# A change to a kernel

A Trainium2 kernel in raw Bass. Each change is traced through the code before it is run; then its result is given, and at the end why.

## The inputs

From the reference program:

~~~python
D_MODEL = 1024
BATCH = 1
SEQ = 512
DEPTH = 1
DEC_BATCH = 8
DEC_SEQ = 8
PAST_LEN = 4096
PAGE_SIZE = 128
M_HEADS = 4
M_DK = D_MODEL // 8
M_DV = D_MODEL // M_HEADS
G_HEADS = 4
G_DK = D_MODEL // 8
G_DV = D_MODEL // G_HEADS
G_RANK = 16
G_TAU = 16.0
D_FF = 2688
CONV_W = 3
PLE_DIM = 256
CHUNK = 64
EPS = 1e-6
MQK_W = M_HEADS * M_DK
MV_W = M_HEADS * M_DV
GK_W = G_HEADS * G_DK
GV_W = G_HEADS * G_DV
IN_SIZES = [MQK_W, MQK_W, MV_W, M_HEADS, M_HEADS, MV_W,
            GK_W, GK_W, GV_W, G_RANK, GV_W,
            D_MODEL, D_MODEL]
N_IN = sum(IN_SIZES)
SPLIT_IDX = [int(v) for v in np.cumsum(IN_SIZES)[:-1]]
kernel_name = "mlstm_gla_gated_hybrid_step"
_drawn_inputs = setup_inputs
def setup_inputs(seed: int = 0) -> dict:
    key = jax.random.key(seed)
    ks = iter(jax.random.split(key, 40))
    def nrm(shape, scale):
        return jax.random.normal(next(ks), shape, jnp.float32) * scale
    def gain(shape):
        return 1.0 + nrm(shape, 0.05)
    d = {}
    d['x_prompt'] = nrm((BATCH, SEQ, D_MODEL), 1.0)
    d['x_sample'] = nrm((DEC_BATCH, DEC_SEQ, D_MODEL), 1.0)
    d['state_mlstm_C'] = nrm((DEPTH, DEC_BATCH, M_HEADS, M_DK, M_DV), 0.05)
    d['state_mlstm_n'] = nrm((DEPTH, DEC_BATCH, M_HEADS, M_DK), 0.5)
    d['state_mlstm_m'] = nrm((DEPTH, DEC_BATCH, M_HEADS), 1.0)
    d['state_gla_S'] = nrm((DEPTH, DEC_BATCH, G_HEADS, G_DK, G_DV), 0.1)
    d['state_ffn_conv'] = nrm((DEPTH, DEC_BATCH, CONV_W - 1, D_FF), 1.0)
    d['p_prompt'] = nrm((DEPTH, BATCH, SEQ, PLE_DIM), 1.0)
    d['p_sample'] = nrm((DEPTH, DEC_BATCH, DEC_SEQ, PLE_DIM), 1.0)
    d['norm_mix_g'] = gain((DEPTH, D_MODEL))
    d['w_in'] = nrm((DEPTH, D_MODEL, N_IN), D_MODEL ** -0.5)
    d['b_mi'] = nrm((DEPTH, M_HEADS), 0.1)
    d['b_mf'] = jnp.linspace(3.0, 6.0, M_HEADS, dtype=jnp.float32)[None, :] + nrm((DEPTH, M_HEADS), 0.1)
    d['g_mnorm'] = gain((DEPTH, MV_W))
    d['w_lr2'] = nrm((DEPTH, G_RANK, GK_W), G_RANK ** -0.5)
    d['b_lr2'] = nrm((DEPTH, GK_W), 0.1)
    d['g_gnorm'] = gain((DEPTH, GV_W))
    d['w_pa'] = nrm((DEPTH, MV_W, D_MODEL), MV_W ** -0.5)
    d['w_pb'] = nrm((DEPTH, GV_W, D_MODEL), GV_W ** -0.5)
    d['w_o'] = nrm((DEPTH, D_MODEL, D_MODEL), 0.5 * D_MODEL ** -0.5)
    d['norm_ffn_g'] = gain((DEPTH, D_MODEL))
    d['w_up'] = nrm((DEPTH, D_MODEL, 2 * D_FF), D_MODEL ** -0.5)
    d['conv_w'] = nrm((DEPTH, CONV_W, D_FF), CONV_W ** -0.5)
    d['conv_b'] = nrm((DEPTH, D_FF), 0.02)
    d['w_down'] = nrm((DEPTH, D_FF, D_MODEL), 0.5 * D_FF ** -0.5)
    d['norm_ple_g'] = gain((DEPTH, D_MODEL))
    d['w_ple_gate'] = nrm((DEPTH, D_MODEL, D_MODEL), D_MODEL ** -0.5)
    d['w_ple_proj'] = nrm((DEPTH, PLE_DIM, D_MODEL), 0.5 * PLE_DIM ** -0.5)
    d['final_norm_g'] = gain((D_MODEL,))
    return d
def setup_inputs(seed=0):
    import zlib
    import numpy as np
    out = dict(_drawn_inputs(seed))
    spreads = {}
    factors = {'g_mnorm': 7.476, 'g_gnorm': 6.989, 'conv_b': 8.0, 'norm_ple_g': 133.857}
    for name, (base, spread) in spreads.items():
        noise = np.random.default_rng([zlib.crc32(name.encode()), seed]).standard_normal(out[name].shape)
        drawn = base * np.exp(spread * noise) if base else spread * noise
        out[name] = __import__('jax').numpy.asarray(drawn.astype(out[name].dtype))
    for name, factor in factors.items():
        out[name] = (out[name] * factor).astype(out[name].dtype)
    return out
~~~

## The kernel

This version passes the check below. Parts that the changes do not touch are left out, as marked.

~~~python
from contextlib import ExitStack
import numpy as np
import concourse.bass as bass
from concourse import mybir
F32 = mybir.dt.float32
F32R = mybir.dt.float32r
I8 = mybir.dt.int8
ALU = mybir.AluOpType
ACT = mybir.ActivationFunctionType
P = 128
D = 1024
KT = D // P
TP, NB, LS = 512, 8, 8
TS = NB * LS
T = TP + TS
HALF = T // 2
EARLY = 6
H = 4
DK, DV = 128, 256
L = 128
NC = TP // L
FF = 2688
FT = FF // P
PLE = 256
PK = PLE // P
RANK = 16
TAU = 16.0
EPS = 1e-6
NY_POOL = 3
NGT = 4
WARM_PRODUCTS = 15
IDLE_PRODUCTS = 7
V_BY_VECTOR = {"mv": (1, 3), "gv": (0, 1, 3)}
UW = 2048
NORM_MIX, NORM_M, NORM_G, NORM_FFN, NORM_PLE, NORM_OUT = range(6)
PROMPT_LEVELS = [64, 32, 16, 8, 4, 2, 1]
SAMPLE_LEVELS = [4, 2, 1]
ZMO, ZGG, ZGA, ZGB = 0, 8, 16, 24
def chunk_span(c):
    return (c * L, L) if c < NC else (TP, TS)
def plan():
# ... lines 42 to 48 left out
    sched = [("norm_in",)]
    def lo(u):
        if u >= 1 and u + 1 < len(units) and units[u + 1] != ("pgate", 4):
            sched.append(("lo", u + 1))
    def unit(kind, i, after=None, before=()):
        u = at[(kind, i)]
        sched.append(("unit", u))
        late = {"mv": 1, "gv": 1, "up": -1, "down": -1, "pproj": 4, "pgate": -1}.get(kind, 0)
        halves = kind == "pgate" and u + 1 < len(units) and units[u + 1] != ("pgate", 4)
        if late < 0 and kind != "pgate":
            lo(u)
        sched.extend(before)
        for n in range(2 if kind == "pgate" else len(tiles_of(kind, i))):
            sched.append(("tile", u, n))
            if halves and n == 0:
                sched.append(("lo_half", u + 1, 0))
            ahead = n == late and (kind, i) in (("gb", 3), ("pa", 3))
            if ahead:
                lo(u)
            sched.extend((after or {}).get(n, ()))
            if n == late and not ahead:
                lo(u)
    def units_of(kind, n, after):
        for i in range(n):
            unit(kind, i, {0: after.get(2 * i, ()), 1: after.get(2 * i + 1, ())})
# ... lines 74 to 86 left out
    def lpre(c, g):
        return [("lsub", c, g), ("lmul", c, g)]
    def gpre(c):
        return [("gpre", c), ("lsub", c, 0), ("gmul", c), ("lmul", c, 0)]
# ... lines 91 to 112 left out
    units_of("pb", 4, {})
    units_of("wo", 4, {})
    for i in range(FT):
        unit("up", i, before=(("rsum", 1), ("rspread", 1)) if i == 0 else ())
    for i in range(2 * KT):
        unit("down", i)
    unit("pproj", 0, {KT - 2: [("rsum", 2)]}, )
    out = {11: [("rsum", 3)], 13: [("rspread", 3), ("yout", 0)], 14: [("yout", 1), ("yout", 2)],
           15: [("yout", n) for n in range(3, 5)]}
    for i in range(4):
        unit("pgate", i, {n: out.get(2 * i + n, ()) for n in range(2)}, before=(("rspread", 2),) if i == 0 else ())
    for i in (2, 3):
        for n in (2, 3):
            g = 2 * i + n + 2
# ... lines 127 to 129 left out
            sched.append(("split", at[("pgate", 4)]))
    for i in (4, 5):
        unit("pgate", i, {n: out.get(2 * i + 4 + n, ()) for n in range(2)}, before=(("rroot", 3),) if i == 4 else ())
    sched += [("rsum", 4), ("rspread", 4)]
    return units, sched
MID = {("mq", 1, 0): {4: ("rspread", 0)},
       ("up", 0, 0): {KT - 1: ("rsum", 1)}, ("up", 0, 1): {4: ("rspread", 1)},
       ("pgate", 0, 0): {KT: ("rspread", 2)}}
SPANS = [(2 * L, T), (0, 2 * L)]
X_PIECES = [(0, 1), (1, 2), (2, 4), (4, 6), (6, 8)]
SECOND_HALF = {1: 1, 3: 2, 5: 3, 13: 5}
PLE_ORDER = [(0, n) for n in range(KT)] + [(1, (n + 4) % KT) for n in range(KT)]
def chunks_of(n):
    return {3: (2, 3, 4), 4: (0, 1)}.get(n, tuple(range(NC + 1)))
def levels_of(c, g):
    return (PROMPT_LEVELS if c < NC else SAMPLE_LEVELS)[2 * g:2 * g + 2]
# ... lines 146 to 156 left out
                                       4: (12, 13), 5: (14, 15)}[i]]
    return [(kind, 2 * i), (kind, 2 * i + 1)]
def aux_jobs(stage):
    if stage[0] in ("rsum", "gkt"):
        return 1 + (stage[0] == "gkt")
    if stage[0] in ("rspread", "bt", "la", "misc"):
        return 1 if stage == ("rspread", 3) else 2
    if stage[0] == "rows":
        return 3 if stage[1] == 3 else 0
    if stage[0] == "m1":
        return 4
    if stage[0] in ("m2", "gout"):
        return 2 * H
    if stage[0] == "lev":
        return len(levels_of(*stage[1:]))
    if stage[0] in ("hout", "hk"):
        return 1 if stage[0] == "hout" else 4
    return 0
def build(nc, ins, outs):
    units, sched = plan()
    tile_at, job_at, nt, nj = {}, {}, 0, 0
    bank_of, use_of, bank0 = [], [], 0
# ... lines 179 to 186 left out
        job_at[s] = nj
# ... lines 188 to 194 left out
    zs = nc.dram_tensor("gate_scratch", [32, P, T], F32).ap()
    hs = nc.dram_tensor("residual_scratch", [KT, P, T], F32).ap()
    with ExitStack() as ctx:
        base = 16512
        where = [base]
        def at(name, shape, dt, offset):
            return nc.alloc_sbuf_tensor_at(name, shape, dt, offset=offset)
        def put(name, shape, dt=F32):
            n = int(np.prod(shape[1:])) * (1 if dt == I8 else 4)
            t = at(name, shape, dt, where[0])
            where[0] += (n + 31) // 32 * 32
            return t
        ident = put("ident", [P, P])
        ones = put("ones", [P, P])
        cmask = put("cmask", [P, 8, P // 2], I8)
        NMASK = where[0]
# ... lines 211 to 223 left out
        CONVST = where[0]
        convst = put("convst", [P, FT, NB, 2])
        stat = put("stat", [P, 3, NC + 1])
        wraw = put("wraw", [P, 2, UW])
        whi = put("whi", [P, 2, UW], F32R)
        wlo = put("wlo", [P, 2, UW], F32R)
        X = where[0]
# ... lines 231 to 233 left out
        VM = X + 36864
        vm = at("vm", [P, NC + 1, H, DV + 1], F32, VM)
        xT = at("xT", fm, F32, VM)
        VG = VM + 20576
# ... lines 238 to 245 left out
        QM = VG + 20480
# ... lines 247 to 258 left out
        QG = QM + 18432
# ... lines 260 to 266 left out
        ST = QG + 18432
        st = [at(f"st{i}", [P, NB, DV + 1], F32, ST + 8224 * i) for i in range(2)]
        gst = at("gst", [P, 2, H, DV], F32, ST + 8224)
        acc0 = at("acc0", [P, T], F32, ST)
        sq = at("sq", [P, 2, T], F32, ST + 2304)
# ... lines 272 to 278 left out
        QB = G0 + 8192
# ... lines 280 to 285 left out
        MK = QB + 6400 + 1056
# ... lines 287 to 290 left out
        rs = at("rs", [P, T], F32, MK + 4608)
        SM = MK + 6912
# ... lines 293 to 295 left out
        rscol = at("rscol", [P, NC + 1], F32, SM + 448)
# ... lines 297 to 300 left out
        both = [(at("both0", [P, 4, P], F32R, VG + 18432), 0), (at("both1", [P, 2, P], F32R, SM + 992), 4),
                (at("both2", [P, 2, P], F32R, CONVST), 6)]
# ... lines 303 to 316 left out
        FS = X + 36864 + 2 * FT * T * 4
        GW = 2 + TP + NB * (2 + LS)
        gbuf = at("gbuf", [P, GW], F32, FS)
        cv = at("cv", [P, GW], F32, FS + 2400)
        sg = at("sg", [P, GW], F32, FS + 4800)
        vrs = at("vrs", [P, T], F32, FS + 7200)
        af = at("af", [P, T], F32, FS + 9504)
        acc = at("acc", [P, T], F32, FS + 11808)
        sq2 = at("sq2", [P, T], F32, FS + 14112)
        rsv = at("rsv", [P, T], F32, FS + 16416)
        convout = at("convout", [P, FT, 2 + 2 * NB], F32, FS + 18720)
        sqp = [sq2, af]
# ... lines 329 to 338 left out
        ps = ctx.enter_context(nc.psum_tensor("ps", [P, 2, 2, 512], F32))
        aux = ctx.enter_context(nc.psum_tensor("aux", [P, 4, 512], F32))
        def sem(name):
            return ctx.enter_context(nc.semaphore(name))
        def sems(name, n):
            return [sem(f"{name}{i}") for i in range(n)]
# ... lines 345 to 358 left out
        aux_ready = sem("aux_ready")
        aux_free = sems("aux_free", 4)
# ... lines 361 to 363 left out
        ident_in = sem("ident_in")
# ... lines 365 to 376 left out
        ms_ready = sem("ms_ready")
        ms_root = sem("ms_root")
        rs_diag = sem("rs_diag")
        rs_ready = sem("rs_ready")
# ... lines 381 to 456 left out
        h3_sq = sem("h3_sq")
# ... lines 458 to 460 left out
        y_ready = sem("y_ready")
        y_out = sem("y_out")
        block = ctx.enter_context(nc.Block())
        def two(ap):
            return ap.rearrange("p (a b) -> p a b", a=2)
        def tile(t):
            return ps[:, t % 2, :, 0:HALF]
        def bcast(ap, n, where_):
            shape = list(ap.shape)
            return ap.unsqueeze(where_).broadcast_to(shape[:where_] + [n] + shape[where_:])
        def f32(ap):
            return ap.bitcast(F32)
        def pair_no(which, p):
            return 2 * (which == "g") + p
        ST_LOADED = [16, 80, 96, 160]
        def hm_of(x, k):
            return x[k // 4][:, k % 4, :]
        def both_of(k):
            x, k0 = both[0 if k < 4 else 1 if k < 6 else 2]
            return x[:, k - k0, :]
        def half_of(e):
            return slice(TS * e, TS * (e + 1))
        h_out_of, tn_need, copied, norms = {}, {}, 0, 0
        for s in sched:
            if s[0] in ("m2", "gout"):
                copied += H
# ... lines 487 to 493 left out
        def m1_no(c):
            return (c + 1) % (NC + 1)
        def pair_of(which):
            return (qt_s, ktok_s, att_s, kh_s, v2_s) if which == "m" else (qt, ktok, att, kh, v2)
        def xl_buffer(c, g, n):
            return (xl01[:, 0], xl01[:, 1], xl2[:, 0], xl3[:, 0])[2 * (g % 2) + n]
        @block.sync
        def _(sp):
            sp.dma_start(gains[:, :, :], ins["gains"]).then_inc(gains_in, 16)
            for u, (kind, i) in enumerate(units):
# ... lines 504 to 507 left out
                if (kind, i) == ("mv", 2):
                    sp.wait_ge(aux_ready, job_at[("rows", 3)] + 3)
                    for h in range(H):
                        for k, x in enumerate((r1, ri)):
# ... lines 512 to 521 left out
                else:
# ... lines 523 to 538 left out
                    else:
                        sp.dma_start(wraw[:, s, :], ins[src][i % 4 if kind == "pgate" else i, :, :]).then_inc(raw_in[s], 16)
            for g, (a, n) in enumerate(PLE_ORDER[:KT + NY_POOL]):
                sp.wait_ge(yp_ready if a else y_ready, g - a * KT + 1)
                lo, hi = SPANS[a]
                sp.dma_start(outs["yT"][:, n, lo:hi], yt[:, n, lo:hi]).then_inc(y_out, 16)
        NCONST = 11 * 16
        def raw_count(u):
            return 16 * (u // 2 + 1)
        def width(u):
            kind, i = units[u]
            if kind == "down":
                return 11 * P if i % 2 == 0 else 10 * P
            return UW
        def used(eng, u):
            kind, i = units[u]
            if kind == "down" and i % 2 == 0:
                eng.wait_ge(half_done, i // 2 + 1)
            else:
                eng.wait_ge(tile_ready, tiles_until[u])
        @block.gpsimd
        def _(pool):
            pool.wait_ge(rs_ready, 5)
            lo, hi = SPANS[1]
            for k, (_, n) in enumerate(PLE_ORDER[KT:KT + NY_POOL]):
                pool.wait_ge(y_pre, k + 1)
                nc.gpsimd.tensor_tensor(yt[:, n, lo:hi], yt[:, n, lo:hi], rsv[:, lo:hi], ALU.mult)\
                    .then_inc(yp_ready, 1)
        @block.tensor
        def _(pe):
            def bank(j):
                if use_of[j] > 1:
                    pe.wait_ge(aux_free[bank_of[j]], use_of[j] - 1)
                return aux[:, bank_of[j], :]
            def slot(t):
                if t >= 2:
                    pe.wait_ge(tile_free[t % 2], t // 2)
            def rsum(n):
                if n == 4:
                    for _ in range(IDLE_PRODUCTS):
                        nc.tensor.matmul(ps[:, 0, 1, 0:P], ones[:, :], ones[:, :], start=True, stop=True)
                pe.wait_ge(sq_sum, n + 1)
                src, b = acc if n else acc0, bank(job_at[("rsum", n)])
                for c in chunks_of(n):
                    t0, ln = chunk_span(c)
                    mm = nc.tensor.matmul(b[0:ln, c:c + 1], src[:, t0:t0 + ln], ones[:, 0:1], start=True, stop=n < 4)
                    if n == 4:
                        if c == 0:
                            pe.wait_ge(h3_sq, 2 * KT)
                        mm = nc.tensor.matmul(b[0:ln, c:c + 1], sqp[(2 * KT - 1) % 2][:, t0:t0 + ln], ones[:, 0:1],
                                              start=False, stop=True)
                mm.then_inc(aux_ready, 1)
            def rspread(n):
                pe.wait_ge(rs_diag, n + 1)
                j, d = job_at[("rspread", n)], vrs if n else sq[:, 1]
                if n >= 3:
                    b, (lo, hi) = bank(j), SPANS[n - 3]
                    full = min(hi, TP)
                    mm = nc.tensor.matmul(b[:, 0:full - lo], ones[:, :], d[:, lo:full], start=True, stop=True)
                    if hi > TP:
                        mm = nc.tensor.matmul(b[:, TP - lo:hi - lo], ones[0:TS, :], d[0:TS, TP:], start=True, stop=True)
                    mm.then_inc(aux_ready, 1)
                    if n == 4:
                        nc.tensor.matmul(bank(j + 1)[:, 0:full - lo], ones[:, :], d[:, lo:full], start=True, stop=True)\
                            .then_inc(aux_ready, 1)
                    return
                nc.tensor.matmul(bank(j), ones[:, :], d[:, 0:TP], start=True, stop=True).then_inc(aux_ready, 1)
                nc.tensor.matmul(bank(j + 1)[:, 0:TS], ones[0:TS, :], d[0:TS, TP:], start=True, stop=True)\
                    .then_inc(aux_ready, 1)
            def rows_of(x):
                return lambda k: x[:, k, :]
            def mid_stage(s):
                (rsum if s[0] == "rsum" else rspread)(s[1])
            def product(t, blocks, hi, lo, s, start=True, stop=True, ready=None, mid={}, low_part=None):
                for n, (col, k) in enumerate(blocks):
                    if n in mid:
                        mid_stage(mid[n])
                    if ready:
                        for q, before in ready:
                            pe.wait_ge(q, before + k + 1)
                    first, last = start and n == 0, stop and n == len(blocks) - 1
                    wh, wl = whi[:, s, col:col + P], wlo[:, s, col:col + P]
# ... lines 621 to 638 left out
            def span_product(t, place, s, low_part, ready=None, mid={}):
                (lo, hi), m = SPANS[place[0]], place[1] % 2
                out = ps[:, t % 2, 0, 0:hi - lo]
                if low_part is None:
                    for k in range(KT):
                        for q, before in ready or ():
                            pe.wait_ge(q, before + k + 1)
                        col = (2 * k + m) * P
                        wh, wl = whi[:, s, col:col + P], wlo[:, s, col:col + P]
# ... lines 648 to 693 left out
            for s in sched:
# ... lines 695 to 790 left out
                            mm = nc.tensor.matmul(b[r, 0:HALF], misc_w[:, k, :], xT[:, k, a * HALF:(a + 1) * HALF],
                                                  start=k < 4, stop=k >= 4)
                        mm.then_inc(aux_ready, 1)
                elif s[0] == "rspread" and s[1] >= 3:
                    rspread(s[1])
                elif s[0] == "rows" and s[1] == 3:
                    pe.wait_ge(row_exp, 4)
                    pe.wait_ge(const_in, NCONST)
# ... lines 799 to 802 left out
                    b = bank(j + 1)
                    nc.tensor.transpose(b[0:TS, 0:P], rr[:, TP:T], ident[:, :]).then_inc(aux_ready, 1)
                    b = bank(j + 2)
                    n = NC + NB
# ... lines 807 to 947 left out
        def _(dve):
            V = nc.vector
            n_step = [0]
            def link(ins):
                n_step[0] += 1
                ins.then_inc(dve_step, 1)
                dve.wait_ge(dve_step, n_step[0])
            def job(j):
                dve.wait_ge(aux_ready, j + 1)
                return aux[:, bank_of[j], :]
            def free(ins, j):
                ins.then_inc(aux_free[bank_of[j]], 1)
            V.memset(ones[:, :], 1.0).then_inc(ones_set, 1)
            V.memset(reset[:, :], 1.0)
            V.memset(qb[:, :, :, :], 0.0)
            V.memset(stat[:, :, :], 1.0)
            V.memset(rscol[:, :], 1.0)
            link(V.memset(rowc[:, :, :], 0.0))
            V.memset(reset[:, 0:TP:L], 0.0)
            V.memset(reset[:, TP:T:LS], 0.0).then_inc(init_done, 1)
            dve.wait_ge(init_done, 1)
            lv = 0
            ng = {"gt": 0, "stg": 0, "tn": 0, "vs": 0}
            def lo_part(u):
                s, n = u % 2, width(u)
                dve.wait_ge(split_hi, u + 1)
                V.tensor_tensor(wlo[:, s, 0:n], wraw[:, s, 0:n], f32(whi[:, s, 0:n]), ALU.subtract)\
                    .then_inc(split_lo, 1)
            def lo_half(u, half):
                s, n = u % 2, width(u) // 2
                cols = slice(half * n, (half + 1) * n)
                dve.wait_ge(split_hi, u + 1)
                i = V.tensor_tensor(wlo[:, s, cols], wraw[:, s, cols], f32(whi[:, s, cols]), ALU.subtract)
                if half == 1:
                    i.then_inc(split_lo, 1)
            def rsum(n, j):
                ms, y, t = stat[:, 0, :], rscol[:, :] if n == 0 else stat[:, 1, :], stat[:, 2, :]
                b = job(j)
                c0, c1 = chunks_of(n)[0], min(chunks_of(n)[-1] + 1, NC)
                i = V.tensor_scalar(ms[:, c0:c1], b[:, c0:c1], 1.0 / D, EPS, ALU.mult, ALU.add)
                if NC in chunks_of(n):
                    for e in range(2):
                        i = V.tensor_scalar(ms[half_of(e), NC:], b[0:TS, NC:NC + 1], 1.0 / D, EPS, ALU.mult, ALU.add)
                free(i, j)
                dve.wait_ge(aux_free[bank_of[j]], use_of[j])
                dve.sem_inc(ms_ready, 1)
                if n != 3:
                    rroot(n)
            def rroot(n):
                ms, y, t = stat[:, 0, :], rscol[:, :] if n == 0 else stat[:, 1, :], stat[:, 2, :]
                c0, c1 = chunks_of(n)[0], min(chunks_of(n)[-1] + 1, NC)
                dve.wait_ge(ms_root, n + 1)
                link(V.reciprocal(y, y))
                link(V.scalar_tensor_tensor(t, y, -0.5, y, ALU.mult, ALU.mult))
                link(V.tensor_tensor(t, t, ms, ALU.mult))
                link(V.scalar_tensor_tensor(y, t, 1.5, y, ALU.add, ALU.mult))
                if n == 0:
                    dve.wait_ge(ident_in, 16)
                d = vrs if n else sq[:, 1]
                i = V.tensor_tensor(d[:, c0 * P:c1 * P].rearrange("p (c s) -> p c s", s=P),
                                    bcast(ident[:, :], c1 - c0, 1), bcast(y[:, c0:c1], P, 2), ALU.mult)
                if NC in chunks_of(n):
                    i = V.tensor_scalar(d[0:TS, TP:], ident[0:TS, 0:TS], y[0:TS, NC:NC + 1], None, ALU.mult)
                i.then_inc(rs_diag, 1)
            def rspread(n, j):
                out = rsv if n else rs
                if n >= 3:
                    lo, hi = SPANS[n - 3]
                    free(V.tensor_copy(out[:, lo:hi], job(j)[:, 0:hi - lo]), j)
                    dve.wait_ge(aux_free[bank_of[j]], use_of[j])
                    dve.sem_inc(rs_ready, 1)
                    return
                free(V.tensor_copy(out[:, 0:TP], job(j)), j)
                i = V.tensor_copy(out[:, TP:], job(j + 1)[:, 0:TS])
                free(i, j + 1)
                for a in range(2):
                    dve.wait_ge(aux_free[bank_of[j + a]], use_of[j + a])
                dve.sem_inc(rs_ready, 1)
            def split_lo_of(dst, src, hi, done):
                V.tensor_tensor(dst, src, f32(hi), ALU.subtract).then_inc(done, 1)
            def add_square(n, x):
                if n == 0:
                    link(V.tensor_tensor(acc[:, :], x, x, ALU.mult))
                else:
                    link(V.tensor_tensor(sq2[:, :], x, x, ALU.mult))
                    i = V.tensor_tensor(acc[:, :], acc[:, :], sq2[:, :], ALU.add)
                    if n == KT - 1:
                        i.then_inc(sq_sum, 1)
                    else:
                        link(i)
            def evac(kind, i, t):
# ... lines 1039 to 1047 left out
                elif kind in ("mo", "gg", "ga", "gb"):
                    k = ng["stg"]
                    ng["stg"] += 1
                    if k >= 2:
                        dve.wait_ge(stg_out[k % 2], 16 * (k // 2))
                    V.tensor_tensor(two(stg[:, k % 2, :]), full, two(rs[:, :]), ALU.mult).then_inc(fr, 1)
                elif kind == "pa":
                    g = gt_take()
                    V.tensor_tensor(two(merged[:, i, :]), full, two(gt[:, g % NGT, :]), ALU.mult).then_inc(fr, 1)
                    dve.wait_ge(fr, t // 2 + 1)
                    dve.sem_inc(gt_used, 1)
                elif kind == "pb":
# ... lines 1060 to 1062 left out
                    g = gt_take()
                    V.tensor_tensor(two(gt[:, g % NGT, :]), full, two(gt[:, g % NGT, :]), ALU.mult).then_inc(fr, 1)
                    dve.wait_ge(fr, t // 2 + 1)
                    link(V.tensor_tensor(merged[:, i, :], merged[:, i, :], gt[:, g % NGT, :], ALU.add))
# ... lines 1067 to 1153 left out
            def merge_ple(g):
                n, (lo, hi) = PLE_ORDER[g][1], SPANS[g // KT]
                x = sgp[:, g % 2, 0:hi - lo]
                if g == 0:
                    dve.wait_ge(pj_ready, KT // 2)
                dve.wait_ge(pg_sig, g + 1)
                link(V.tensor_tensor(x, x, pj[:, n, lo:hi], ALU.mult))
                V.tensor_tensor(h3[:, n, lo:hi], x, h2[:, n, lo:hi], ALU.add).then_inc(h3_new, 1)
# ... lines 1162 to 1174 left out
            def yout(n):
                lo, hi = SPANS[0]
                V.scalar_tensor_tensor(yt[:, n, lo:hi], h3[:, n, lo:hi], gains[:, NORM_OUT, n:n + 1],
                                       rsv[:, lo:hi], ALU.mult, ALU.mult).then_inc(y_ready, 1)
            def gt_take():
                k = ng["gt"]
                ng["gt"] += 1
                dve.wait_ge(gt_sig, k + 1)
                return k
            def tnorm(which, c):
# ... lines 1185 to 1188 left out
                S = [nsm[:, k, 0:hn] for k in range(6)]
# ... lines 1190 to 1207 left out
            def tnorm_apply(which, c):
# ... lines 1209 to 1211 left out
                S = [nsm[:, k, 0:hn] for k in range(6)]
# ... lines 1213 to 1227 left out
            for s in sched:
# ... lines 1229 to 1259 left out
                elif s[0] == "tile":
# ... lines 1261 to 1273 left out
                    elif i[1] in V_BY_VECTOR[kind]:
                        h, c = i
                        if kind == "gv" and h == 0:
                            dve.wait_ge(cp_out, 16)
                            dve.wait_ge(aux_ready, job_at[("m1", NC - 1)] + 4)
                        dve.wait_ge(tile_ready, t + 1)
                        dst = vm[:, c, h, 0:DV] if kind == "mv" else vg[:, c, h, :]
# ... lines 1281 to 1286 left out
                elif s[0] == "misc_scale":
# ... lines 1288 to 1295 left out
                    free(i, jm)
                    dve.wait_ge(aux_free[bank_of[jm]], use_of[jm])
                    dve.sem_inc(aux_free[bank_of[jm + 1]], 1)
                    V.tensor_tensor(misc_t[:, :], misc_t[:, :], rs[0:32, :], ALU.mult).then_inc(misc_out, 1)
                    for n in range(2):
                        dve.wait_ge(tile_free[n], 1)
                        V.tensor_tensor(mq[:, n, :], mq[:, n, :], rs[:, :], ALU.mult).then_inc(fm_ready, 1)
                elif s[0] == "both":
                    dve.wait_ge(a_lo, KT)
# ... lines 1305 to 1307 left out
                        i = V.tensor_copy(x[:, :, TS:], f32(alo[:, k0:k1, TP:T]))
                    i.then_inc(both_ready, 1)
                elif s[0] == "rspread":
                    if s[1] == 4:
                        for n in range(5, KT):
                            yout(n)
                        b, (lo, hi) = job(j), SPANS[1]
                        for _, n in PLE_ORDER[KT + NY_POOL:]:
                            V.scalar_tensor_tensor(yt[:, n, lo:hi], h3[:, n, lo:hi], gains[:, NORM_OUT, n:n + 1],
                                                   b[:, 0:hi - lo], ALU.mult, ALU.mult).then_inc(y_ready, 1)
                    else:
                        rspread(s[1], j)
                elif s[0] == "rroot":
                    rroot(s[1])
                elif s[0] == "yout":
                    yout(s[1])
                elif s[0] == "rows" and s[1] == 0:
                    dve.wait_ge(const_in, NCONST)
                    dve.wait_ge(misc_rows, 48)
                    R = [x[:, :] for x in rowt]
# ... lines 1328 to 1358 left out
                    def spread(dst, row, k):
                        for lo, hi, n, w, c0 in ((0, TP, NC, L, 0), (TP, T, NB, LS, NC)):
                            V.tensor_tensor(dst[:, lo:hi].rearrange("p (c s) -> p c s", s=w),
                                            row[:, lo:hi].rearrange("p (c s) -> p c s", s=w),
                                            bcast(rowc[:, k, c0:c0 + n], w, 2), ALU.add)
# ... lines 1364 to 1524 left out
                        def late(x):
                            return x.rearrange("p h (b s) -> p h b s", s=2 * w)[:, :, :, w:]
# ... lines 1527 to 1637 left out
        def _(act):
            A = nc.scalar
            n_step = [0]
            def link(ins):
                n_step[0] += 1
                ins.then_inc(act_step, 1)
                act.wait_ge(act_step, n_step[0])
            def hi_part(u):
                s, n = u % 2, width(u)
                act.wait_ge(raw_in[s], raw_count(u))
                if u >= 2:
                    used(act, u - 2)
                A.activation(whi[:, s, 0:n], wraw[:, s, 0:n], ACT.Copy).then_inc(split_hi, 1)
            def root(src, dst, done):
                A.activation(dst, src, ACT.Sqrt).then_inc(done, 1)
# ... lines 1653 to 1660 left out
            def gate_load():
                k = ng["gl"]
                if k >= len(gate_use):
                    return
                ng["gl"] += 1
                if k >= NGT:
                    act.wait_ge(gt_used, k - NGT + 1)
                z = gate_use[k][0]
                act.wait_ge(stg_out[z % 2], 16 * (z // 2 + 1))
                act.dma_start(gt[:, k % NGT, :], zs[z, :, :]).then_inc(gt_in[k % NGT], 16)
            def gate_sigmoid():
                k = ng["gt"]
                ng["gt"] += 1
                act.wait_ge(gt_in[k % NGT], 16 * (k // NGT + 1))
                silu = gate_use[k][1]
                if silu:
                    m = sum(x[1] for x in gate_use[:k])
                    if m:
                        act.wait_ge(silu_used, m)
                A.activation(sgt[:, :] if silu else gt[:, k % NGT, :], gt[:, k % NGT, :], ACT.Sigmoid).then_inc(gt_sig, 1)
            def square(g):
                n, (lo, hi) = PLE_ORDER[g][1], SPANS[g // KT]
                act.wait_ge(h3_new, g + 1)
                if g >= 2:
                    m = g - 2
                    if m % KT == KT - 1:
                        act.wait_ge(sq_sum, 4)
                    else:
                        act.wait_ge(sq_used, m - m // KT + 1)
                A.activation(sqp[g % 2][:, lo:hi], h3[:, n, lo:hi], ACT.Square).then_inc(h3_sq, 1)
                if 0 <= g - KT < NY_POOL:
                    A.activation(yt[:, n, lo:hi], h3[:, n, lo:hi], ACT.Copy,
                                 scale=gains[:, NORM_OUT, n:n + 1]).then_inc(y_pre, 1)
            def state_load(q):
                if q == 2:
                    for k in range(4):
                        act.wait_ge(st_out[0][k], 16 * 2)
                    act.wait_ge(cp_out, 32)
                src = ins["C_in"] if q < 2 else ins["S_in"]
                for e in range(2):
                    act.dma_start(st[e][:, :, 0:DV], src[2 * (q % 2) + e, :, :, :]).then_inc(st_in[e], 16)
            def state_reload(q, i):
                src = ins["C_in"] if q < 2 else ins["S_in"]
                for e in range(2):
                    act.wait_ge(st_out[e][i], 16 * q)
                    act.dma_start(st[e][:, i:NB:4, 0:DV], src[2 * (q % 2) + e, :, i:NB:4, :]).then_inc(st_in[e], 16)
            def copy_out(j, dst, src_p, wd):
                act.wait_ge(aux_ready, j + 1)
                i = A.activation(dst, aux[0:src_p, bank_of[j], 0:wd], ACT.Copy)
                i.then_inc(aux_free[bank_of[j]], 1)
                act.wait_ge(aux_free[bank_of[j]], use_of[j])
                act.sem_inc(h_out, 1)
# ... lines 1713 to 1718 left out
            for s in sched:
# ... lines 1720 to 1744 left out
                elif s[0] == "tile":
# ... lines 1746 to 1793 left out
                    elif kind == "wo":
# ... lines 1795 to 1798 left out
                        A.activation(ahi[:, i, :], hst[:, i % 2, :], ACT.Copy,
                                     scale=gains[:, NORM_FFN, i:i + 1]).then_inc(c_hi, 1)
                    elif kind == "gate":
                        act.wait_ge(ff_g, 2 * i + 1)
                        A.activation(convout[:, i, 0:2], gbuf[:, TP:TP + 2], ACT.Copy)
                        A.activation(convout[:, i, 2:].rearrange("p (b s) -> p b s", s=2),
                                     gbuf[:, 2 + TP:].rearrange("p (b s) -> p b s", s=2 + LS)[:, :, LS:],
                                     ACT.Copy).then_inc(ff_g, 1)
                        act.wait_ge(ff_cv, i + 1)
                        A.activation(sg[:, 2:], cv[:, 2:], ACT.Sigmoid).then_inc(ff_sg, 1)
                    elif kind == "val":
                        act.wait_ge(ff_pre, i + 1)
                        if i == 0:
                            act.wait_ge(hs_out[0], 16 * KT // 2)
                            act.wait_ge(hs_out[1], 16 * KT // 2)
                        A.activation(achi[:, i, :], af[:, :], ACT.Copy).then_inc(ff_hi, 1)
                        if i == FT - 1:
                            act.wait_ge(tile_ready, tt + 1)
# ... lines 1817 to 1820 left out
                    elif kind == "down" and i == 0:
                        act.wait_ge(p_in, 16)
                        A.activation(phi[:, :, :], praw[:, :, :], ACT.Copy).then_inc(p_hi, PK)
                    elif kind == "pproj":
                        if i == 0:
                            act.wait_ge(h2_new, KT)
                        if i < KT // 2:
                            for k in (2 * i, 2 * i + 1):
                                A.activation(ehi[:, k, :], h2[:, k, :], ACT.Copy,
                                             scale=gains[:, NORM_PLE, k:k + 1]).then_inc(e_hi, 1)
                        else:
                            act.wait_ge(tile_ready, tt + 1)
                            A.activation(pj[:, i, :].rearrange("p (a b) -> p a b", a=2), ps[:, tt % 2, :, 0:HALF],
                                         ACT.Copy).then_inc(tile_free[tt % 2], 1)
                            act.wait_ge(tile_free[tt % 2], tt // 2 + 1)
                            act.sem_inc(pj_ready, 1)
# ... lines 1837 to 1842 left out
                            square(k)
                elif s[0] == "rsum":
                    n = s[1]
                    act.wait_ge(ms_ready, n + 1)
                    root(stat[:, 0, :], rscol[:, :] if n == 0 else stat[:, 1, :], ms_root)
                elif s == ("rspread", 4):
                    lo, hi = SPANS[1]
                    act.wait_ge(aux_ready, j + 2)
                    A.activation(rsv[:, lo:hi], aux[:, bank_of[j + 1], 0:hi - lo], ACT.Copy).then_inc(rs_ready, 1)
                    for k, (_, n) in enumerate(PLE_ORDER[KT + NY_POOL:]):
                        act.wait_ge(y_ready, KT + k + 1)
                        act.dma_start(outs["yT"][:, n, lo:hi], yt[:, n, lo:hi]).then_inc(y_out, 16)
                elif s[0] == "both":
# ... lines 1856 to 1858 left out
                elif s == ("rows", 0):
                    act.wait_ge(row_abs, 1)
                    x = rowt[ROW_T][:, :]
                    link(A.activation(x, x, ACT.Exp, scale=-1.0))
                    A.activation(x, x, ACT.Ln, bias=1.0).then_inc(row_ln, 1)
                elif s == ("rows", 2):
                    act.wait_ge(row_pre, 1)
# ... lines 1866 to 1967 left out
def pack(w, width):
    k, n = w.shape
    v = w.reshape(k // P, P, n // width, width).transpose(2, 1, 0, 3)
    return np.ascontiguousarray(v).reshape(n // width, P, k // P * width)
def vec(g):
    return np.ascontiguousarray(g.reshape(-1, P).T)
# ... lines 1974 to 1988 left out
def kernel(x_prompt, x_sample, state_mlstm_C, state_mlstm_n, state_mlstm_m, state_gla_S,
# ... lines 1990 to 1995 left out
    def tokens(p, s):
        x = np.concatenate([a(p).reshape(TP, -1), a(s).reshape(TS, -1)], axis=0)
        return np.ascontiguousarray(x.T.reshape(-1, P, T).transpose(1, 0, 2))
# ... lines 1999 to 2007 left out
    up = a(w_up)[0].reshape(D, 2, FT, P).transpose(0, 2, 1, 3).reshape(D, 2 * FF)
# ... lines 2009 to 2028 left out
    ins = {n: nc.dram_tensor(f"in_{n}", x.shape, mybir.dt.from_np(x.dtype), kind="ExternalInput").ap()
# ... lines 2030 to 2032 left out
    outs = {n: nc.dram_tensor(f"out_{n}", s, F32, kind="ExternalOutput").ap() for n, s in shapes.items()}
# ... lines 2034 to 2038 left out
    cv = conv.transpose(2, 1, 0).reshape(2 + 2 * NB, FF)
# ... lines 2040 to 2047 left out
~~~

## The check

Each version is built for the chip and then run in the instruction-level simulator with its race detector on. The run must end, and the outputs must be finite and agree with the reference within bounds. A version can fail by a data race, a semaphore race, a deadlock, NaN or inf, wrong values, a read of memory that it has not written, or a refusal by the build. The simulator fills memory that was never written with NaN and refuses most reads of bytes that still belong to an earlier tile.

## Change 1, to the kernel above

~~~diff
--- before.py
+++ after.py
@@ -113,14 +113,14 @@
     units_of("pb", 4, {})
     units_of("wo", 4, {})
     for i in range(FT):
-        unit("up", i, before=(("rsum", 1), ("rspread", 1)) if i == 0 else ())
+        unit("up", i, before=(("rsum", 1),) if i == 0 else ())
     for i in range(2 * KT):
         unit("down", i)
     unit("pproj", 0, {KT - 2: [("rsum", 2)]}, )
-    out = {11: [("rsum", 3)], 13: [("rspread", 3), ("yout", 0)], 14: [("yout", 1), ("yout", 2)],
+    out = {11: [("rsum", 3)], 13: [("yout", 0)], 14: [("yout", 1), ("yout", 2)],
            15: [("yout", n) for n in range(3, 5)]}
     for i in range(4):
-        unit("pgate", i, {n: out.get(2 * i + n, ()) for n in range(2)}, before=(("rspread", 2),) if i == 0 else ())
+        unit("pgate", i, {n: out.get(2 * i + n, ()) for n in range(2)})
     for i in (2, 3):
         for n in (2, 3):
             g = 2 * i + n + 2
@@ -130,11 +130,10 @@
             sched.append(("split", at[("pgate", 4)]))
     for i in (4, 5):
         unit("pgate", i, {n: out.get(2 * i + 4 + n, ()) for n in range(2)}, before=(("rroot", 3),) if i == 4 else ())
-    sched += [("rsum", 4), ("rspread", 4)]
+    sched += [("rsum", 4), ("rroot", 4)]
     return units, sched
 MID = {("mq", 1, 0): {4: ("rspread", 0)},
-       ("up", 0, 0): {KT - 1: ("rsum", 1)}, ("up", 0, 1): {4: ("rspread", 1)},
-       ("pgate", 0, 0): {KT: ("rspread", 2)}}
+       ("up", 0, 0): {KT - 1: ("rsum", 1)}}
 SPANS = [(2 * L, T), (0, 2 * L)]
 X_PIECES = [(0, 1), (1, 2), (2, 4), (4, 6), (6, 8)]
 SECOND_HALF = {1: 1, 3: 2, 5: 3, 13: 5}
@@ -157,10 +156,12 @@
                                        4: (12, 13), 5: (14, 15)}[i]]
     return [(kind, 2 * i), (kind, 2 * i + 1)]
 def aux_jobs(stage):
-    if stage[0] in ("rsum", "gkt"):
-        return 1 + (stage[0] == "gkt")
+    if stage[0] == "rsum":
+        return 2 if stage[1] in (1, 2) else 1
+    if stage[0] == "gkt":
+        return 2
     if stage[0] in ("rspread", "bt", "la", "misc"):
-        return 1 if stage == ("rspread", 3) else 2
+        return 2
     if stage[0] == "rows":
         return 3 if stage[1] == 3 else 0
     if stage[0] == "m1":
@@ -224,6 +225,7 @@
         CONVST = where[0]
         convst = put("convst", [P, FT, NB, 2])
         stat = put("stat", [P, 3, NC + 1])
+        epsc = put("epsc", [P, 1])
         wraw = put("wraw", [P, 2, UW])
         whi = put("whi", [P, 2, UW], F32R)
         wlo = put("wlo", [P, 2, UW], F32R)
@@ -480,6 +482,14 @@
             return x[:, k - k0, :]
         def half_of(e):
             return slice(TS * e, TS * (e + 1))
+        def sums_of(n, j):
+            k, (lo, hi) = bank_of[j], SPANS[n - 3] if n >= 3 else (0, T)
+            if n >= 3:
+                return aux[:, k, 0:hi - lo], lo, hi
+            assert bank_of[j + 1] == k + 1
+            return aux[:, k:k + 2, 0:HALF], lo, hi
+        def like(n, ap):
+            return ap if n >= 3 else two(ap)
         h_out_of, tn_need, copied, norms = {}, {}, 0, 0
         for s in sched:
             if s[0] in ("m2", "gout"):
@@ -578,30 +588,29 @@
                     for _ in range(IDLE_PRODUCTS):
                         nc.tensor.matmul(ps[:, 0, 1, 0:P], ones[:, :], ones[:, :], start=True, stop=True)
                 pe.wait_ge(sq_sum, n + 1)
-                src, b = acc if n else acc0, bank(job_at[("rsum", n)])
+                j = job_at[("rsum", n)]
+                if n in (1, 2):
+                    for a in range(2):
+                        nc.tensor.matmul(bank(j + a)[:, 0:HALF], ones[:, :], acc[:, a * HALF:(a + 1) * HALF],
+                                         start=True, stop=True).then_inc(aux_ready, 1)
+                    return
+                if n >= 3:
+                    lo, hi = SPANS[n - 3]
+                    b = bank(j)[:, 0:hi - lo]
+                    mm = nc.tensor.matmul(b, ones[:, :], acc[:, lo:hi], start=True, stop=n == 3)
+                    if n == 4:
+                        pe.wait_ge(h3_sq, 2 * KT)
+                        mm = nc.tensor.matmul(b, ones[:, :], sqp[(2 * KT - 1) % 2][:, lo:hi], start=False, stop=True)
+                    mm.then_inc(aux_ready, 1)
+                    return
+                b = bank(j)
                 for c in chunks_of(n):
                     t0, ln = chunk_span(c)
-                    mm = nc.tensor.matmul(b[0:ln, c:c + 1], src[:, t0:t0 + ln], ones[:, 0:1], start=True, stop=n < 4)
-                    if n == 4:
-                        if c == 0:
-                            pe.wait_ge(h3_sq, 2 * KT)
-                        mm = nc.tensor.matmul(b[0:ln, c:c + 1], sqp[(2 * KT - 1) % 2][:, t0:t0 + ln], ones[:, 0:1],
-                                              start=False, stop=True)
+                    mm = nc.tensor.matmul(b[0:ln, c:c + 1], acc0[:, t0:t0 + ln], ones[:, 0:1], start=True, stop=True)
                 mm.then_inc(aux_ready, 1)
             def rspread(n):
                 pe.wait_ge(rs_diag, n + 1)
-                j, d = job_at[("rspread", n)], vrs if n else sq[:, 1]
-                if n >= 3:
-                    b, (lo, hi) = bank(j), SPANS[n - 3]
-                    full = min(hi, TP)
-                    mm = nc.tensor.matmul(b[:, 0:full - lo], ones[:, :], d[:, lo:full], start=True, stop=True)
-                    if hi > TP:
-                        mm = nc.tensor.matmul(b[:, TP - lo:hi - lo], ones[0:TS, :], d[0:TS, TP:], start=True, stop=True)
-                    mm.then_inc(aux_ready, 1)
-                    if n == 4:
-                        nc.tensor.matmul(bank(j + 1)[:, 0:full - lo], ones[:, :], d[:, lo:full], start=True, stop=True)\
-                            .then_inc(aux_ready, 1)
-                    return
+                j, d = job_at[("rspread", n)], sq[:, 1]
                 nc.tensor.matmul(bank(j), ones[:, :], d[:, 0:TP], start=True, stop=True).then_inc(aux_ready, 1)
                 nc.tensor.matmul(bank(j + 1)[:, 0:TS], ones[0:TS, :], d[0:TS, TP:], start=True, stop=True)\
                     .then_inc(aux_ready, 1)
@@ -791,8 +800,6 @@
                             mm = nc.tensor.matmul(b[r, 0:HALF], misc_w[:, k, :], xT[:, k, a * HALF:(a + 1) * HALF],
                                                   start=k < 4, stop=k >= 4)
                         mm.then_inc(aux_ready, 1)
-                elif s[0] == "rspread" and s[1] >= 3:
-                    rspread(s[1])
                 elif s[0] == "rows" and s[1] == 3:
                     pe.wait_ge(row_exp, 4)
                     pe.wait_ge(const_in, NCONST)
@@ -962,6 +969,7 @@
             V.memset(qb[:, :, :, :], 0.0)
             V.memset(stat[:, :, :], 1.0)
             V.memset(rscol[:, :], 1.0)
+            V.memset(epsc[:, :], EPS)
             link(V.memset(rowc[:, :, :], 0.0))
             V.memset(reset[:, 0:TP:L], 0.0)
             V.memset(reset[:, TP:T:LS], 0.0).then_inc(init_done, 1)
@@ -981,44 +989,49 @@
                 if half == 1:
                     i.then_inc(split_lo, 1)
             def rsum(n, j):
-                ms, y, t = stat[:, 0, :], rscol[:, :] if n == 0 else stat[:, 1, :], stat[:, 2, :]
-                b = job(j)
-                c0, c1 = chunks_of(n)[0], min(chunks_of(n)[-1] + 1, NC)
-                i = V.tensor_scalar(ms[:, c0:c1], b[:, c0:c1], 1.0 / D, EPS, ALU.mult, ALU.add)
-                if NC in chunks_of(n):
-                    for e in range(2):
-                        i = V.tensor_scalar(ms[half_of(e), NC:], b[0:TS, NC:NC + 1], 1.0 / D, EPS, ALU.mult, ALU.add)
+                if n:
+                    dve.wait_ge(aux_ready, j + aux_jobs(("rsum", n)))
+                    x, lo, hi = sums_of(n, j)
+                    V.tensor_scalar(like(n, vrs[:, lo:hi]), x, 1.0 / D, EPS, ALU.mult, ALU.add)
+                    if n < 3:
+                        rroot(n)
+                    return
+                ms, b = stat[:, 0, :], job(j)
+                i = V.tensor_scalar(ms[:, 0:NC], b[:, 0:NC], 1.0 / D, EPS, ALU.mult, ALU.add)
+                for e in range(2):
+                    i = V.tensor_scalar(ms[half_of(e), NC:], b[0:TS, NC:NC + 1], 1.0 / D, EPS, ALU.mult, ALU.add)
                 free(i, j)
                 dve.wait_ge(aux_free[bank_of[j]], use_of[j])
                 dve.sem_inc(ms_ready, 1)
-                if n != 3:
-                    rroot(n)
-            def rroot(n):
-                ms, y, t = stat[:, 0, :], rscol[:, :] if n == 0 else stat[:, 1, :], stat[:, 2, :]
-                c0, c1 = chunks_of(n)[0], min(chunks_of(n)[-1] + 1, NC)
-                dve.wait_ge(ms_root, n + 1)
-                link(V.reciprocal(y, y))
+                rroot(n)
+            def newton(y, t, ms):
                 link(V.scalar_tensor_tensor(t, y, -0.5, y, ALU.mult, ALU.mult))
                 link(V.tensor_tensor(t, t, ms, ALU.mult))
                 link(V.scalar_tensor_tensor(y, t, 1.5, y, ALU.add, ALU.mult))
-                if n == 0:
-                    dve.wait_ge(ident_in, 16)
-                d = vrs if n else sq[:, 1]
-                i = V.tensor_tensor(d[:, c0 * P:c1 * P].rearrange("p (c s) -> p c s", s=P),
-                                    bcast(ident[:, :], c1 - c0, 1), bcast(y[:, c0:c1], P, 2), ALU.mult)
-                if NC in chunks_of(n):
-                    i = V.tensor_scalar(d[0:TS, TP:], ident[0:TS, 0:TS], y[0:TS, NC:NC + 1], None, ALU.mult)
-                i.then_inc(rs_diag, 1)
-            def rspread(n, j):
-                out = rsv if n else rs
-                if n >= 3:
-                    lo, hi = SPANS[n - 3]
-                    free(V.tensor_copy(out[:, lo:hi], job(j)[:, 0:hi - lo]), j)
+            def rroot(n):
+                dve.wait_ge(ms_root, n + 1)
+                if n:
+                    j = job_at[("rsum", n)]
+                    lo, hi = sums_of(n, j)[1:]
+                    y = rsv[:, lo:hi]
+                    free(V.reciprocal(y, y), j)
                     dve.wait_ge(aux_free[bank_of[j]], use_of[j])
+                    if n < 3:
+                        dve.sem_inc(aux_free[bank_of[j + 1]], 1)
+                    newton(y, cv[:, lo:hi], vrs[:, lo:hi])
                     dve.sem_inc(rs_ready, 1)
                     return
-                free(V.tensor_copy(out[:, 0:TP], job(j)), j)
-                i = V.tensor_copy(out[:, TP:], job(j + 1)[:, 0:TS])
+                y = rscol[:, :]
+                link(V.reciprocal(y, y))
+                newton(y, stat[:, 2, :], stat[:, 0, :])
+                dve.wait_ge(ident_in, 16)
+                V.tensor_tensor(sq[:, 1, 0:TP].rearrange("p (c s) -> p c s", s=P), bcast(ident[:, :], NC, 1),
+                                bcast(y[:, 0:NC], P, 2), ALU.mult)
+                V.tensor_scalar(sq[0:TS, 1, TP:], ident[0:TS, 0:TS], y[0:TS, NC:NC + 1], None, ALU.mult)\
+                    .then_inc(rs_diag, 1)
+            def rspread(n, j):
+                free(V.tensor_copy(rs[:, 0:TP], job(j)), j)
+                i = V.tensor_copy(rs[:, TP:], job(j + 1)[:, 0:TS])
                 free(i, j + 1)
                 for a in range(2):
                     dve.wait_ge(aux_free[bank_of[j + a]], use_of[j + a])
@@ -1308,17 +1321,17 @@
                         i = V.tensor_copy(x[:, :, TS:], f32(alo[:, k0:k1, TP:T]))
                     i.then_inc(both_ready, 1)
                 elif s[0] == "rspread":
+                    rspread(s[1], j)
+                elif s[0] == "rroot":
                     if s[1] == 4:
                         for n in range(5, KT):
                             yout(n)
-                        b, (lo, hi) = job(j), SPANS[1]
+                    rroot(s[1])
+                    if s[1] == 4:
+                        lo, hi = SPANS[1]
                         for _, n in PLE_ORDER[KT + NY_POOL:]:
                             V.scalar_tensor_tensor(yt[:, n, lo:hi], h3[:, n, lo:hi], gains[:, NORM_OUT, n:n + 1],
-                                                   b[:, 0:hi - lo], ALU.mult, ALU.mult).then_inc(y_ready, 1)
-                    else:
-                        rspread(s[1], j)
-                elif s[0] == "rroot":
-                    rroot(s[1])
+                                                   rsv[:, lo:hi], ALU.mult, ALU.mult).then_inc(y_ready, 1)
                 elif s[0] == "yout":
                     yout(s[1])
                 elif s[0] == "rows" and s[1] == 0:
@@ -1843,12 +1856,16 @@
                             square(k)
                 elif s[0] == "rsum":
                     n = s[1]
-                    act.wait_ge(ms_ready, n + 1)
-                    root(stat[:, 0, :], rscol[:, :] if n == 0 else stat[:, 1, :], ms_root)
-                elif s == ("rspread", 4):
+                    if n:
+                        act.wait_ge(aux_ready, j + aux_jobs(s))
+                        x, lo, hi = sums_of(n, j)
+                        A.activation(like(n, rsv[:, lo:hi]), x, ACT.Sqrt, bias=epsc[:, :], scale=1.0 / D)\
+                            .then_inc(ms_root, 1)
+                    else:
+                        act.wait_ge(ms_ready, 1)
+                        root(stat[:, 0, :], rscol[:, :], ms_root)
+                elif s == ("rroot", 4):
                     lo, hi = SPANS[1]
-                    act.wait_ge(aux_ready, j + 2)
-                    A.activation(rsv[:, lo:hi], aux[:, bank_of[j + 1], 0:hi - lo], ACT.Copy).then_inc(rs_ready, 1)
                     for k, (_, n) in enumerate(PLE_ORDER[KT + NY_POOL:]):
                         act.wait_ge(y_ready, KT + k + 1)
                         act.dma_start(outs["yT"][:, n, lo:hi], yt[:, n, lo:hi]).then_inc(y_out, 16)
~~~

### Trace

1. Inventory, in diff order.
- `plan`: `("rspread", 1..4)` go, and `("rroot", 4)` ends the schedule. `MID` loses `rspread` 1 and 2.
- `aux_jobs`: `rsum` 1 and 2 take two aux banks, and 0, 3 and 4 take one. `rspread` is always 2.
- New SBUF tile `epsc` [P,1], which moves the later offsets by 32 bytes.
- `sums_of`: views of aux banks k, k+1 (288 columns each), or of one bank; `like` gives the `vrs` and `rsv` operands the same shape.
- PE `rsum`: an all-ones [128,128] product over `acc` for n>=1. PE `rspread` stays for n=0 only.
- DVE: memset of `epsc`. `rsum` writes `vrs` from PSUM. `rroot` runs reciprocal and Newton over `rsv`, with `cv` as scratch. `rspread` writes `rs` only.
- DVE stages `rroot` 4 and `yout`; the y products read `rsv`, not PSUM.
- ACT: Sqrt from PSUM into `rsv`, bias `epsc`; the output DMAs move to `rroot` 4.

2. Plan and job counts. Does `rroot(3)` come before its first reader? `rsum(3)` is keyed 11, `rroot(3)` stands before `pgate` 4, and `yout(0)` is keyed 13, after it. The lines that place key 11 are left out, but the printed part shows g = 2i+n+2 reaching 8..11. `sums_of` asserts `bank_of[j + 1] == k + 1`. The bank rule is partly left out, so whether the assert holds cannot be formed from the page. `bank0` suggests a placement rule exists, and nothing printed contradicts the assert.

3. PE `rsum(1)`: `bank(j + a)[:, 0:HALF]`, a = 0 and 1. Each writes 288 fp32 = 1152 bytes, within a 2048-byte bank, and each adds 1 to `aux_ready`, so the total is job j plus 2. `rsum(3)`: span (256,576), 320 columns, one bank. `rsum(4)`: span (0,256), start=True with stop=False, wait `h3_sq` >= 16, then start=False over the same 256 columns. The first write set exactly those bits, so the second adds. All 128 output partitions get the column sum, which is what the old diagonal spread produced.

4. `epsc`. Who writes it before ACT reads it? `V.memset(epsc[:, :], EPS)` stands before the linked `rowc` memset and `init_done`. ACT's first read comes after `aux_ready` of `rsum(1)`, which PE issues after `sq_sum` >= 2, far down DVE's queue past those waits. A [P,1] bias pointer is legal for ACTIVATE. The SBUF total cannot be added up because several `put` calls are left out; growth is 32 bytes.

5. Semaphore counts. `ms_ready`: DVE adds 1 at n=0 only, and ACT waits for 1. `ms_root`: ACT adds one for each n=0..4, and DVE waits n+1 = 1..5. `rs_ready`: `rspread(0)` gives 1, `rroot` 1..4 give 2..5, and Pool waits 5, which `newton`'s last link precedes. `rs_diag`: 1 only, and PE `rspread(0)` waits 1.
`aux_free`: the reciprocal frees bank k. For n<3, DVE waits for that and then does `sem_inc` on bank k+1. ACT's read is covered by `ms_root`, and DVE's own read precedes the reciprocal on its queue. PE cannot overwrite a bank early.

6. Can ACT overwrite `rsv` before old readers finish? At n=3 ACT writes `rsv[:, 256:576]` after `aux_ready`. PE needed `sq_sum` 4, which takes the squares of g=0..7, hence the `h3_new` values, hence DVE's merges and the gate evacuations that precede them. At n=4 the wait `h3_sq` >= 16 does the same for span (0,256), and `yout(5..7)` read only 256:576. At n=1 the address of `rsv` may overlap `rs`; the `rs` readers printed are earlier DVE instructions behind the same chain. These are ordered.

7. DVE arithmetic. `V.tensor_scalar(like(n, vrs[:, lo:hi]), x, ...)` is not linked. The next reader of `vrs` is the second Newton step, after the reciprocal's completion wait and one linked step, so it does not depend on the drain. `y` is waited on through `aux_free`, then the links. Newton computes y(1.5 - 0.5·y²·ms), the same formula as before. `cv` as scratch: DVE writes it again later, and ACT's sigmoid reads of it end with `ff_sg`. Aliases of `cv` outside the FFN phase are in left-out lines.

8. Are the two readers of the sum banks ordered? DVE at n=1:
`dve.wait_ge(aux_ready, j + aux_jobs(("rsum", n)))`, then `V.tensor_scalar(... x ...)`.
ACT: `act.wait_ge(aux_ready, j + aux_jobs(s))`, then `A.activation(... x, ACT.Sqrt ...)`.
Both wait for j+2 on one semaphore, and both take `x = aux[:, k:k + 2, 0:HALF]`, all 128 partitions of banks k and k+1. No wait separates them: `ms_root` orders only DVE's reciprocal, which follows DVE's PSUM read, and `ms_ready` is no longer used for n>=1.
In the previous code DVE read PSUM first, waited for its completion, and raised `ms_ready`; ACT then took the root from SBUF `stat`. That ordering is gone.

9. Does read against read matter? The Trainium skill's PSUM page says that two engines on one bank and quadrant at once raise `PSUM_COLLISION`, reads against reads included, with wrong data for the colliding readers. Both engines are released by the same PE increment. DVE streams 576 elements (about 0.6 us at 0.96 GHz) and ACT 576 at 1.2 GHz, so the streams overlap if neither engine is late. The old `rspread(4)` made PE repeat its product into `bank(j + 1)` so that ACT and DVE each read their own bank; that separation is removed too. The same pairing recurs at n=2 on two banks, and at n=3 and 4 on one bank. Whether the simulator's detector counts a pair of reads is not printed, though the check covers PSUM bank conflicts.

10. Tail. `rroot(4)` on DVE makes y for n in the remaining order with `y_ready`, and ACT waits `KT + k + 1` with KT = 8 earlier increments from `yout(0..7)`. Pool reads `yt` after `y_pre` and `rsv` after `rs_ready` 5. No cycle: ACT's Sqrt waits only on PE, DVE waits on ACT, and PE's bank reuse waits on DVE.

11. Weighing. Counts, freeing, values and the reuse of `rsv` close. Unseen lines leave the bank assert and `cv`'s aliases open, without evidence against them. The one unordered pair the printed lines show is the ACT Sqrt and the DVE scale reading the same aux banks at `rsum(1)`, first met there and repeated at 2, 3 and 4. The forecast is a PSUM bank conflict between those two reads; the remaining chance is that the detector lets two reads share a bank.

Verdict before the run: it fails with a data race (chance of passing: 40 in 100).

### Result

The version failed with a data race.

~~~text
PsumBankConflict: PSUM bank conflict (core 0): Activation READ(aux) and the earlier DVE READ(aux) both use PSUM bank 4, partitions 0-31, and nothing orders them: the earlier instruction is DVE instruction #875 and engine Activation is only synchronized with DVE instructions through #872.
Prior Instruction I-12255 : DVE TensorScalarPtr wait:S[aux_ready]>=243 out=[dt.float32@vrs_159_set:[[576, 128], [1, 576]]] in=[dt.float32@aux_set:[[2048, 128], [512, 2], [1, 288]], 0.0009765625, 0.000001] op0=AluOpType.mult reverse0=False op1=AluOpType.add reverse1=False apply_transpose=False is_tensor_scalar_addr=False is_scalar_tensor_tensor=False is_tensor_tensor_scan=False negate_second_output=False 
Current Instruction I-14185 : ACT Activation wait:S[aux_ready]>=243 out=[dt.float32@rsv_163_set:[[576, 128], [1, 576]]] in=[dt.float32@aux_set:[[2048, 128], [512, 2], [1, 288]], dt.float32@epsc_67_set:[[1, 128], [1, 1]], 0.0009765625, 0] func=ActivationFunctionType.Sqrt  update:S[ms_root]++1
~~~

## Trying a fix

Step 8 found it: DVE #875, the scale into `vrs`, and ACT's Sqrt into `rsv` both read PSUM bank 4 after `aux_ready` >= 243, while ACT is synchronized with DVE only through #872. The repair must order the reads for n=1..4; `ms_ready`, still raised once at n=0, fits.

~~~diff
--- before.py
+++ after.py
@@ -993,5 +993,5 @@
                     dve.wait_ge(aux_ready, j + aux_jobs(("rsum", n)))
                     x, lo, hi = sums_of(n, j)
-                    V.tensor_scalar(like(n, vrs[:, lo:hi]), x, 1.0 / D, EPS, ALU.mult, ALU.add)
+                    V.tensor_scalar(like(n, vrs[:, lo:hi]), x, 1.0 / D, EPS, ALU.mult, ALU.add).then_inc(ms_ready, 1)
                     if n < 3:
                         rroot(n)
@@ -1859,4 +1859,5 @@
                     if n:
                         act.wait_ge(aux_ready, j + aux_jobs(s))
+                        act.wait_ge(ms_ready, n + 1)
                         x, lo, hi = sums_of(n, j)
                         A.activation(like(n, rsv[:, lo:hi]), x, ACT.Sqrt, bias=epsc[:, :], scale=1.0 / D)\
~~~

The scale's completion raises `ms_ready` to n+1 and ACT waits for that count, so its Sqrt follows the DVE read on every sum bank. DVE waits for ACT only later, at `ms_root`, so no cycle arises. The counts run 1 to 5, each increment after the first following the previous `ms_root` wait. What stays open is a second fault behind the first, above all `cv` as scratch, whose aliases are in left-out lines. Chance of passing: 83 in 100.

The patched version passed the check.

The pass confirms that ordering the two reads removes the conflict, and that no second fault lay behind it under the check; the patched version was not run on a chip. The patch cures the fault: ACT's Sqrt now starts after DVE's scale has completed. It gives up the overlap of those two reads and keeps the rest of the change. Moving the scale behind `dve.wait_ge(ms_root, n + 1)`, before the reciprocal's `free`, would be another place.

## Why change 1 failed

The rule, in the message and on the Trainium skill's PSUM page, is that two engines may not be on one bank and quadrant at once, reads included. The page measured ScalarE-read with VectorE-read raising the error on 20 of 20 executes, mostly with wrong data, so on a chip the run would report the error, and the values read could be wrong, when the reads overlap. Before the change, ACT's root read SBUF `stat`, behind DVE's completed read of the bank.

The trace in hindsight. The forecast was right. Steps 8 and 9 decided it, and they hold. The last clause of step 3 is false: the old diagonal spread carried the inverse roots to all partitions, while the new product carries the sums. The doubt left in steps 9 and 11, whether the detector counts two reads, is settled by the message: it does. The version was built and reached the simulator, so the assert `bank_of[j + 1] == k + 1`, which step 2 left to unprinted lines, held. Step 7 left aliases of `cv` to unprinted lines; the patched version still uses `cv` as scratch and passed, which settles it for the check. Step 4's space sum also rested on left-out lines, and the build accepted it. Step 9's conflicts at the later sums are not shown by the message, which reports one pair of reads.

To carry over. When a change lets ScalarE and VectorE both consume a matmul result straight from PSUM, check that the completion of one read is waited for before the other starts, or that the two reads use different banks or different quadrants. A shared wait on the producer does not order the two reads, and reads of one bank and quadrant conflict.
